# Transformer block: GLA and latent attention, MLP, gating, pooling, attention, FFNs

A Trainium2 kernel in Tile, and a series of changes to it. Each change is traced through the code, then its result is given.

The kernel runs seven stages over 512 tokens with 1024 features; the residual stays in SBUF as eight `x` tiles, and each stage adds to it. Python generators (`spawn`, `drive`) decide the order in which instructions are issued, and a cost model (`Pace`) with the conditions `room` and `has` paces them. Weights come as units through three `ws` slots and are split into high and low parts in four `wh` and four `wl` slots; `mm3` multiplies with three matmuls, so activations too are kept as pairs made by `hilo`. Most working tiles share the 64 slots of tag `s2`, and the eight PSUM banks share tag `ps`, counted by `bank` and `free`. Tile places the semaphores and gives a tile its slot at its first write.

## The inputs

The reference program's inputs, by name, type and shape:

~~~text
x: float32 [1, 512, 1024]
p: float32 [1, 1, 512, 256]
positions: int32 [1, 512]
attn_norm: float32 [1, 1024]
w_in: float32 [1, 1024, 1968]
gla_gate_w2: float32 [1, 16, 256]
gla_gate_b: float32 [1, 256]
gla_out_norm: float32 [1, 128]
mla_q_norm: float32 [1, 256]
mla_w_uq: float32 [1, 256, 768]
mla_kv_norm: float32 [1, 128]
mla_w_ukv: float32 [1, 128, 1024]
qk_norm_q: float32 [1, 96]
qk_norm_k: float32 [1, 96]
w_out: float32 [1, 1024, 1024]
mlp_norm: float32 [1, 1024]
w_mlp_up: float32 [1, 1024, 4096]
w_mlp_down: float32 [1, 4096, 1024]
ple_norm: float32 [1, 1024]
w_ple_gate: float32 [1, 1024, 1024]
b_ple_gate: float32 [1, 1024]
w_ple_proj: float32 [1, 256, 1024]
mix_norm_2: float32 [2, 1024]
ffn_norm_2: float32 [2, 1024]
pool_w_2: float32 [1, 4, 256, 256]
pool_b_2: float32 [1, 1024]
pool_scale_2: float32 [1, 1024]
attn_wqkv_2: float32 [1, 1024, 3072]
attn_q_norm_2: float32 [1, 64]
attn_k_norm_2: float32 [1, 64]
attn_rel_bias_2: float32 [1, 16, 513]
attn_wo_2: float32 [1, 1024, 1024]
ffn_w_gate_2: float32 [2, 1024, 2816]
ffn_w_val_2: float32 [2, 1024, 2816]
ffn_conv_w_2: float32 [2, 3, 2816]
ffn_conv_b_2: float32 [2, 2816]
ffn_w_out_2: float32 [2, 2816, 1024]
~~~

## The kernel

This version passes the check below. Parts that the changes do not touch are left out, as marked.

~~~python
from contextlib import ExitStack
import numpy as np
import concourse.bass as bass
import concourse.tile as tile
from concourse import mybir
from concourse._compat import with_exitstack
F32 = mybir.dt.float32
F32R = mybir.dt.float32r
I32 = mybir.dt.int32
AF = mybir.ActivationFunctionType
OP = mybir.AluOpType
AX = mybir.AxisListType
P = 128
T = 512
NT = T // P
DM = 1024
KD = DM // P
FF1 = 4096
FF2 = 2816
EPS = 1e-6
NEG = -1e30
LEVELS = (64, 32, 16, 8, 4, 2, 1)
WINDOWS = (2, 4, 8, 16)
PW = 144
TWO_PI = 6.283185307179586
RC1 = 6.28125
RC2 = 0.00193500518798828125
RC3 = TWO_PI - RC1 - RC2
MAGIC = 12582912.0
def groups(n):
    k = -(-n // 8)
    size = [n // k + (i < n % k) for i in range(k)]
    at, out = 0, []
    for s in size:
        out.append(list(range(at, at + s)))
        at += s
    return out
G1 = groups(FF1 // P)
G2 = groups(FF2 // P)
COLS = {}
ncol = 0
for _name, _n in (
    ("attn_norm", 8), ("mlp_norm", 8), ("ple_norm", 8), ("b_ple", 8), ("mix0", 8), ("mix1", 8), ("ffn0", 8),
    ("ffn1", 8), ("pool_b", 8), ("pool_s", 8), ("q_norm", 2), ("kv_norm", 1), ("mla_gq", 1), ("mla_gk", 1),
    ("att_gq", 1), ("att_gk", 1), ("cw0", 66), ("cw1", 66), ("cb0", 22), ("cb1", 22),
):
    COLS[_name] = ncol
    ncol += _n
class Pace:
    def __init__(self):
        self.free = dict.fromkeys(("tensor", "vector", "scalar", "gpsimd", "sync"), 0.0)
        self.ready, self.open, self.banks, self.table = {}, {}, [0.0] * 8, None
        self.mine, self.step = set(), 0
    def allot(self, tile):
        self.ready[tile.tensor.name] = self.banks.pop(0)
        self.open[tile.tensor.name] = (0, 0.0)
    def give_up(self, n):
        for name in sorted(self.open, key=lambda k: self.open[k][0])[-n:]:
            self.banks.append(self.open.pop(name)[1])
    @staticmethod
    def size(x):
        return int(np.prod(x.shape[1:]))
    def note(self, engine, op, args, kw):
        aps = [x for x in list(args) + list(kw.values()) if hasattr(x, "tensor") and hasattr(x, "free_size")]
        outs = aps[:1] + ([kw["accum_out"]] if kw.get("accum_out") is not None else [])
        ins = aps[1:] + (aps[:1] if op == "copy_predicated" else [])
        n, m = self.size(outs[0]), max([self.size(x) for x in ins], default=0)
        if engine == "tensor":
# ... lines 69 to 103 left out
    def __init__(self, pace, name, real):
        self.pace, self.name, self.real = pace, name, real
    def __getattr__(self, op):
        call = getattr(self.real, op)
        def issue(*args, **kw):
            self.pace.note(self.name, op, args, kw)
            return call(*args, **kw)
        return issue
class Engines:
    def __init__(self, pace, nc):
        for name in pace.free:
            setattr(self, name, Engine(pace, name, getattr(nc, name)))
class Norm:
    def __init__(self, gain):
        self.gain, self.xs, self.acc, self.count = gain, [None] * KD, None, 0
        self.ms = self.r = self.R = None
    def has(self, k):
        return lambda: self.xs[k] is not None
    def has_r(self):
        return self.r is not None
    def has_row(self):
        return self.R is not None
class Block:
    NS, N3, NSM = 64, 8, 48
    NW, NL = 4, 3
    AHEAD_M, AHEAD_A = (1, 1), (3, 2)
    SLACK = 0.1
    ROOM = 5
    PM, PG = 2, 3
    DEC, SCT = 1, 2
    HELP = 0.0
    def __init__(self, ctx, tc, a):
        self.pace = Pace()
        self.tc, self.nc, self.a = tc, Engines(self.pace, tc.nc), a
        self.sp = ctx.enter_context(tc.tile_pool(name="sp", bufs=1))
        self.pp = ctx.enter_context(tc.tile_pool(name="pp", bufs=1, space=bass.MemoryType.PSUM))
# ... lines 140 to 145 left out
    def spawn(self, gen, prio):
        self.issued += 1
        self.tasks.append([(prio, self.issued), gen, None])
        self.step(self.tasks[-1])
    def step(self, task):
        try:
            task[2] = next(task[1])
        except StopIteration:
            self.tasks = [u for u in self.tasks if u is not task]
    def drive(self):
        ready = self.pace.ready
        while self.tasks:
# ... lines 158 to 162 left out
            if not able:
                if any(callable(t[2]) and t[2]() for t in self.tasks):
                    continue
                assert not self.tasks, "tasks wait for each other"
                return
            now = self.pace.free["tensor"] + self.SLACK
            best = min([(t[0], t) for at, t in able if at <= now], default=None, key=lambda e: e[0])
            self.step(best[1] if best else min(able, key=lambda e: (e[0], e[1][0]))[1])
    def has(self, what):
        return lambda: what in self.done
    def room(self, most=None):
        most = self.ROOM if most is None else most
        return lambda: self.banks <= most
    def slot(self, name, dt=F32, shape=(P, T)):
        return self.sp.tile(list(shape), dt, tag="s2", bufs=self.NS, name=name)
    def slot3(self, name, dt=F32, shape=(P, 768)):
        return self.sp.tile(list(shape), dt, tag="s3", bufs=self.N3, name=name)
    def small(self, name, n, dt=F32):
        return self.sp.tile([P, 16], dt, tag="sm", bufs=self.NSM, name=name)[:, :n]
    def bank(self, name):
        self.banks += 1
        assert self.banks <= 8
        t = self.pp.tile([P, T], F32, tag="ps", bufs=8, name=name)
        self.pace.allot(t)
        return t
    def free(self, n=1):
        self.banks -= n
        self.pace.give_up(n)
    def col(self, name, i=0, rows=slice(0, P)):
        c = COLS[name] + i
        return self.cols[rows, c:c + 1]
    def load_units(self, most=None):
        while self.n_load < min(self.n_split + self.NL, len(self.units)) and (most is None or self.n_load < most):
            src, cols = self.units[self.n_load]
            t = self.sp.tile([P, 1024], F32, tag="ws", bufs=self.NL, name="ws")
# ... lines 198 to 200 left out
    def split_unit(self):
# ... lines 202 to 205 left out
        h = self.sp.tile([P, 1024], F32R, tag="wh", bufs=self.NW, name="wh")
        l = self.sp.tile([P, 1024], F32R, tag="wl", bufs=self.NW, name="wl")
# ... lines 208 to 216 left out
    def splitter(self):
        while self.n_split < len(self.units):
            yield lambda: self.n_split - self.n_free < self.NW
            self.load_units()
            yield [self.loaded[self.n_split]] + ([self.freed_by[self.n_split - self.NW]] if self.n_split >= self.NW else [])
            self.split_unit()
    def unit(self, *shape):
        n = self.n_use
        self.n_use += 1
        yield lambda: n in self.ready_units
        cols = self.units[n][1]
        assert cols == shape[0] * shape[1], (cols, shape)
        self.got = tuple(t[:, :cols].rearrange("p (k n) -> p k n", k=shape[0]) for t in self.ready_units.pop(n))
    def used(self, ps):
        self.freed_by.append(ps)
        self.freed.append(self.pace.ready[ps.tensor.name])
        self.n_free += 1
# ... lines 234 to 239 left out
    def mm3(self, out, a, b, start, stop):
        mm = self.nc.tensor.matmul
        mm(out, a[0], b[0], start=start, stop=False, skip_group_check=True)
        mm(out, a[0], b[1], start=False, stop=False, skip_group_check=True)
        mm(out, a[1], b[0], start=False, stop=stop, skip_group_check=True)
    def hilo(self, name, src, scale=None, rows=P, cols=T):
        nc = self.nc
        h, l = self.slot(name + "h", F32R), self.slot(name + "l", F32R)
        hh, ll = h[:rows, :cols], l[:rows, :cols]
        if scale is None:
            nc.scalar.activation(hh, src, AF.Copy)
            nc.vector.tensor_sub(ll, src, hh.bitcast(F32))
        else:
            nc.scalar.activation(hh, src, AF.Copy, scale=scale)
            nc.vector.scalar_tensor_tensor(ll, src, scale, hh.bitcast(F32), op0=OP.mult, op1=OP.subtract)
        return h, l
    def power(self, name, src, n):
        out = self.small(name, n)
        self.nc.gpsimd.tensor_tensor(out, src, self.mhalf[:, :n], op=OP.pow)
        return out
    def fm(self, ps, unit, acts, at=0, n=None):
        n = n or unit[0].shape[1]
        for k in range(n):
# ... lines 263 to 279 left out
    def prep(self, norm, d, x, row=True):
        yield [x]
        norm.xs[d] = self.hilo("xs", x, scale=self.col(norm.gain, d))
        self.square(norm, x, row)
# ... lines 284 to 294 left out
    def stats(self, norm, row):
# ... lines 296 to 303 left out
        norm.ms = self.small("ms", NT)
        nc.vector.tensor_scalar(norm.ms, ps[:, :NT], 1.0 / DM, EPS, op0=OP.mult, op1=OP.add)
        self.free()
        norm.r = self.power("r", norm.ms, NT)
        if not row:
            return
        yield [norm.r]
        dg = self.slot("dg")
        for j in range(NT):
            nc.vector.tensor_scalar(dg[:, j * P:(j + 1) * P], self.ident, norm.r[:, j:j + 1], None, op0=OP.mult)
        yield self.room(7)
        yield [dg]
        ps = self.bank("psr")
        nc.tensor.matmul(ps, self.ones, dg, start=True, stop=True)
        R = self.slot("R")
        nc.scalar.activation(R, ps, AF.Copy)
        self.free()
        norm.R = R
    def add_to(self, m, ps, after):
        yield [ps]
        self.nc.vector.tensor_add(self.x[m], self.x[m], ps)
        self.free()
        after(m)
    def units_mix(self):
        a = self.a
        u = [(a["w_ckv"][0], 1024), (a["w_cq"][0], 1024), (a["w_cq"][1], 1024), (a["w_misc"][0], 512)]
        u += [(a["w_gqk"][i], 1024) for i in range(4)]
        u += [(a["w_gv"][i], 1024) for i in range(4)] + [(a["w_gr"][i], 1024) for i in range(4)]
        u += [(a["w_out"][i], 1024) for i in range(8)]
        return u
    def mix_start(self, norm):
        nc, a = self.nc, self.a
        xin = []
        def load(d):
            t = self.slot("xin")
            nc.sync.dma_start(t, a["xT"][d])
            xin.append(t)
        def split(d):
            norm.xs[d] = self.hilo("xs", xin[d], scale=self.col(norm.gain, d))
        load(0)
        load(1)
        self.load_units(1)
        for d in range(2, KD):
            load(d)
        self.load_units(2)
        nc.sync.dma_start(self.ident, a["c_ident"])
        self.load_units(3)
        split(0)
        split(1)
        self.split_unit()
        for d in range(2, KD):
            split(d)
        self.split_unit()
        for d in range(KD):
            self.square(norm, xin[d], late=False)
        self.split_unit()
        self.wu_in = []
        for src, n in [(a["w_ukv"][0][:, i * 512:(i + 1) * 512], 512) for i in range(2)] + [
                (a["w_uq"][g][:, k * 384:(k + 1) * 384], 384) for g in range(2) for k in range(2)]:
            t = self.slot("wu")
            nc.sync.dma_start(t[:, :n], src)
            self.wu_in.append((t, n))
        self.gla_m = [self.slot(f"gm{i}", F32R) for i in range(3)]
        tmp = []
        for i, n in enumerate((512, 384, 256)):
            t = self.slot("gmf")
            nc.sync.dma_start(t[:, :n], a["c_decay"][:, 512 * i:512 * i + n] if i < 2 else a["c_decay"][:, 896:1152])
            tmp.append((i, n, t))
        self.mask = self.slot("mask", I32)
        nc.sync.dma_start(self.mask[:, :448], a["c_mask"])
        self.rows = self.slot("rows")
        nc.sync.dma_start(self.rows[:, :192], a["g_rows"].partition_broadcast(P))
        self.w2 = self.rows[:, 192:448]
        nc.sync.dma_start(self.w2[32:49], a["gate_w2"])
        pi, inv = self.small("pi", NT, I32), self.small("inv", 16)
        nc.sync.dma_start(pi, a["pos"])
        nc.sync.dma_start(inv, a["c_freq"].partition_broadcast(P))
        def later():
            yield lambda: norm.count == KD
            yield [t for _, _, t in tmp] + [self.rows, pi, inv]
            for i, n, t in tmp:
                nc.vector.tensor_copy(self.gla_m[i][:, :n], t[:, :n])
            self.gkc = self.small("gkc", 1)
            nc.vector.tensor_mul(self.gkc[:96], self.col("mla_gq", rows=slice(0, 96)),
                                 self.col("mla_gk", rows=slice(0, 96)))
            yield from self.rope_tables(pi, inv)
        return later()
# ... lines 391 to 463 left out
    def rotate(self, out, src, tab, j, n):
        v = self.nc.vector
        C, S = (t[:, j] if j is not None else t for t in tab)
# ... lines 467 to 469 left out
        if j is not None:
            C = C[:, None, :].to_broadcast([P, n, 32])
            S = S[:, None, :].to_broadcast([P, n, 32])
# ... lines 473 to 476 left out
    def mla(self, norm):
# ... lines 478 to 575 left out
        for pr in range(4):
            yield lambda: pr in self.heads
            yield from self.attend(pr, lambda k, h, pr=pr: vm[k][:, (2 * pr + h) * 64:(2 * pr + h + 1) * 64],
                                   lambda t, pr=pr: qscale[t][:, 2 * pr:2 * pr + 2], None, "m", *self.AHEAD_M)
    def attend(self, pr, vals, scale, bias, name, ahead, scored):
        nc, v, s = self.nc, self.nc.vector, self.nc.scalar
        qk = self.heads.pop(pr)
# ... lines 583 to 646 left out
        def finish():
            yield lambda: count[1] == NT
            yield [ob]
            self.att[pr] = self.hilo("om", ob)
            self.free()
# ... lines 652 to 659 left out
        def finish(i, ps):
            yield norm.has_row
            yield [ps, norm.R]
            t = self.slot("gqk")
            if i < 2:
                v.scalar_tensor_tensor(t, ps, 0.125, norm.R, op0=OP.mult, op1=OP.mult)
            else:
                v.tensor_mul(t, ps, norm.R)
            self.free()
            (self.gq if i < 2 else self.gk)[i % 2] = t
# ... lines 670 to 677 left out
    def gla_values(self, norm):
        v, s = self.nc.vector, self.nc.scalar
        for which in range(2):
            dst = [self.slot("vg" if which == 0 else "gg") for j in range(NT)]
            for g in range(2):
# ... lines 683 to 685 left out
                for j in range(NT):
                    s.activation(dst[j][:, g * 256:(g + 1) * 256], pss[j // 2][:, (j % 2) * 256:(j % 2 + 1) * 256],
                                 AF.Copy if which == 0 else AF.Silu, scale=norm.r[:, j:j + 1])
                self.free(2)
            if which == 0:
                self.vg = dst
                self.done.add("v")
            else:
                self.gg = dst
                for t in dst:
                    v.tensor_mul(t.rearrange("p (h i) -> p h i", h=4), t.rearrange("p (h i) -> p h i", h=4),
                                 self.rows[:, None, :128].to_broadcast([P, 4, 128]))
                self.done.add("g")
    def gla(self):
        nc, v, s = self.nc, self.nc.vector, self.nc.scalar
        yield lambda: self.gl is not None
        la, zs = [], []
        for b in range(2):
            yield self.room(6)
            yield [self.gl, self.w2]
            ps = self.bank("pz")
            for c in range(2):
                j = 2 * b + c
                nc.tensor.matmul(ps[:, c * 256:(c + 1) * 256], self.gl[32:49, j * P:(j + 1) * P], self.w2[32:49],
                                 start=True, stop=True, skip_group_check=True)
            yield [ps]
            na, z = self.slot("na"), self.slot("lz")
            s.activation(na, ps, AF.Abs)
            v.tensor_scalar(z, ps, 0.0, None, op0=OP.min)
            self.free()
            zs.append((na, z))
        for na, z in zs:
            s.activation(na, na, AF.Exp, scale=-1.0)
        for na, z in zs:
            s.activation(na, na, AF.Ln, bias=self.ones[:, :1])
        for na, z in zs:
            yield [na, z]
            v.tensor_sub(z, z, na)
            yield [z]
            h, l = self.slot("lah", F32R), self.slot("lal", F32R)
            s.activation(h, z, AF.Copy, scale=1.0 / 16)
            v.scalar_tensor_tensor(l, z, 1.0 / 16, h.bitcast(F32), op0=OP.mult, op1=OP.subtract)
            la.append((h, l))
        del zs, na, z
        self.gl = None
        yield lambda: None not in self.gq + self.gk
        qk = []
        for ft in range(2):
            t = self.slot("qk")
            v.tensor_mul(t, self.gq[ft], self.gk[ft])
            qk.append(t)
        yield self.room(7)
        yield qk
        pd = self.bank("pd")
        for ft in range(2):
            for j in range(NT):
                nc.tensor.matmul(pd[:, 4 * j + 2 * ft:4 * j + 2 * ft + 2], qk[ft][:, j * P:(j + 1) * P], self.halves,
                                 start=True, stop=True, skip_group_check=True)
        diag = self.small("diag", 16)
        v.tensor_copy(diag, pd[:, :16])
        self.free()
        del qk
        dec, sct, out = {}, {}, []
        qpad = [[self.slot("gqt") for i in range(2)] for ft in range(2)]
        for ft in range(2):
            for i in range(2):
                nc.gpsimd.memset(qpad[ft][i], 0.0)
        def decays():
            for j in range(NT):
                js = slice(j * P, (j + 1) * P)
                yield lambda: len(dec) < self.DEC
                got = []
                for ft in range(2):
                    h, l = (t[:, (j % 2) * 256 + ft * P:(j % 2) * 256 + ft * P + P] for t in la[j // 2])
                    es = []
                    for i, n in enumerate((512, 384, 256)):
                        yield self.room(7)
                        yield [h, l, self.gla_m[i]]
                        ps = self.bank("pe")
                        nc.tensor.matmul(ps[:, :n], h, self.gla_m[i][:, :n], start=True, stop=False)
                        nc.tensor.matmul(ps[:, :n], l, self.gla_m[i][:, :n], start=False, stop=True)
                        e = self.slot("dec")
                        s.activation(e[:, :n], ps[:, :n], AF.Exp)
                        self.free()
                        es.append(e)
                    q, k = self.gq[ft][:, js], self.gk[ft][:, js]
                    qq, kk = qpad[ft], []
                    for i, n in enumerate((4, 3)):
                        yield [es[i]]
                        ev = es[i][:, :n * P].rearrange("p (l t) -> p l t", l=n)
                        b = self.slot("gkt")
                        nc.gpsimd.tensor_mul(b[:, :n * P].rearrange("p (l t) -> p l t", l=n), ev,
                                             k[:, None, :].to_broadcast([P, n, P]))
                        kk.append(b)
                        for l_ in range(n):
                            hb = LEVELS[4 * i + l_]
                            ev = es[i][:, l_ * P:(l_ + 1) * P].rearrange("p (n a b) -> p n a b", a=2, b=hb)[:, :, 1, :]
                            qv = q.rearrange("p (n a b) -> p n a b", a=2, b=hb)[:, :, 1, :]
                            for c in range(2):
                                rs = slice(c * 64, c * 64 + 64)
                                dst = qq[i][rs, l_ * P + c * 64:l_ * P + c * 64 + 64].rearrange("p (n b) -> p n b", b=hb)
                                v.tensor_mul(dst, ev[rs], qv[rs])
                    yield [es[2]]
                    c = self.slot("gcd")
                    v.tensor_mul(c[:, :P], es[2][:, :P], q)
                    v.tensor_mul(c[:, P:2 * P], es[2][:, P:2 * P], k)
                    v.tensor_copy(c[:, 2 * P:2 * P + 1], es[2][:, P - 1:P])
                    got.append((qq, kk, c))
                dec[j] = got
        def scores():
            for j in range(NT):
                yield lambda: j in dec and len(sct) < self.SCT
                sc = self.slot("sct")
                sc4 = sc.rearrange("p (f c t) -> p f c t", f=2, c=2)
                v.tensor_mul(sc.rearrange("p (h t) -> p h t", h=4), self.ident[:, None, :].to_broadcast([P, 4, P]),
                             diag[:, 4 * j:4 * j + 4, None].to_broadcast([P, 4, P]))
                for l0 in (0, 4):
                    ls = range(l0, min(l0 + 4, 7))
                    for ft in range(2):
                        qq, kk, _ = dec[j][ft]
                        yield self.room(6)
                        yield [qq[l0 // 4], kk[l0 // 4]]
                        ps = self.bank("plv")
                        for l in ls:
                            cs = slice((l - l0) * P, (l - l0 + 1) * P)
                            nc.tensor.matmul(ps[:, cs], kk[l0 // 4][:, cs], qq[l0 // 4][:, cs], start=True, stop=True,
                                             skip_group_check=True)
                        for l in ls:
                            hb = LEVELS[l]
                            at = (l - l0) * P
                            mk = self.mask[:, l * 64:(l + 1) * 64].rearrange("p (n b) -> p n b", b=hb)
                            n = 64 // hb
                            v.copy_predicated(
                                sc4[:, ft].rearrange("p c (n a b) -> p c n a b", a=2, b=hb)[:, :, :, 1, :],
                                mk[:, None].to_broadcast([P, 2, n, hb]),
                                ps[:, at:at + P].rearrange("p (c n b) -> p c n b", c=2, b=hb))
                        self.free()
                sct[j] = sc
        def finish(j, po):
            js = slice(j * P, (j + 1) * P)
            yield self.has("g")
            yield [po]
            sq = self.slot("osq")
            s.activation(sq, po, AF.Square)
            yield [sq]
            ss = self.small("oss", 4)
            v.tensor_reduce(ss, sq.rearrange("p (h i) -> p h i", h=4), axis=AX.X, op=OP.add)
            v.tensor_scalar(ss, ss, 1.0 / 128, EPS, op0=OP.mult, op1=OP.add)
            ro = self.power("ro", ss, 4)
            yield [ro]
            on = self.slot("on")
            for hd in range(4):
                hs = slice(hd * P, (hd + 1) * P)
                v.scalar_tensor_tensor(on[:, hs], po[:, hs], ro[:, hd:hd + 1], self.gg[j][:, hs], op0=OP.mult, op1=OP.mult)
            yield self.room(7)
            yield [on]
            if self.og is None:
                self.og = [(self.slot("ogh", F32R), self.slot("ogl", F32R)) for h in range(4)]
            ps = self.bank("pot")
            for hd in range(4):
                nc.tensor.transpose(ps[:, hd * P:(hd + 1) * P], on[:, hd * P:(hd + 1) * P], self.ident)
            for hd in range(4):
                s.activation(self.og[hd][0][:, js], ps[:, hd * P:(hd + 1) * P], AF.Copy)
            for hd in range(4):
                v.tensor_sub(self.og[hd][1][:, js], ps[:, hd * P:(hd + 1) * P], self.og[hd][0][:, js].bitcast(F32))
            self.free()
            out.append(j)
            if len(out) == NT:
                self.done.add("gla")
# ... lines 855 to 859 left out
        for j in range(NT):
# ... lines 861 to 886 left out
            if j + 1 < NT:
# ... lines 888 to 905 left out
                state = new
    def part_out(self, acts, after=lambda m: None):
        n = len(acts)
        for u in range(n):
            yield from self.unit(8, 128)
            unit = self.got
            for i in range(8 // n):
                yield self.room()
                ps = self.bank("pw")
                yield from self.fm(ps, unit, acts, i * n, n)
                if i == 8 // n - 1:
                    self.used(ps)
                self.spawn(self.add_to(8 // n * u + i, ps, after), 0)
    def load_x(self, name):
        tiles = [self.slot(name) for d in range(KD)]
        for d in range(KD):
            self.nc.sync.dma_start(tiles[d], self.a["xT"][d])
        return tiles
    def mix(self, norm, after):
# ... lines 925 to 940 left out
            self.used(ps)
            self.spawn(self.latent(i, ps, norm), 0)
        yield from self.gla_inputs(norm)
        yield norm.has_r
        yield from self.gla_values(norm)
        norm.xs = unit = None
        self.x = self.load_x("x")
        yield lambda: None not in self.att[:2]
        yield from self.part_out(self.att[:2])
        yield self.has("gla")
        yield from self.part_out(self.og)
        yield lambda: None not in self.att
        yield from self.part_out(self.att[2:], after)
        self.att = self.og = self.gg = self.vg = self.gq = self.gk = None
    def units_mlp(self):
        a = self.a
        ups = [[(a["w_up"][i], 1024) for i in g] for g in G1]
        downs = [[(a["w_down"][gi * 8 + m], len(g) * 128) for m in range(KD)] for gi, g in enumerate(G1)]
        return self.weave(ups, downs)
    @staticmethod
    def weave(ups, downs):
        out = list(ups[0])
        for i in range(1, len(ups)):
            out += ups[i] + downs[i - 1]
        return out + downs[-1]
    def down(self, acts, after):
        for m in range(KD):
            yield from self.unit(len(acts), 128)
            unit = self.got
            yield self.room()
            ps = self.bank("pdn")
            yield from self.fm(ps, unit, acts)
            self.used(ps)
            self.spawn(self.add_to(m, ps, after), 0)
    def product(self, norm, name, finish):
        yield from self.unit(8, 128)
        unit = self.got
        yield self.room()
        ps = self.bank(name)
        yield from self.fm(ps, unit, norm.xs)
        self.used(ps)
        self.spawn(finish(ps), 0)
    def mlp(self, norm, after):
        v, s = self.nc.vector, self.nc.scalar
        def finish(acts, i, ps):
            yield norm.has_row
            yield [ps, norm.R]
            t = self.slot3("ht")[:, :T]
            v.scalar_tensor_tensor(t, ps, 0.0, norm.R, op0=OP.max, op1=OP.mult)
            self.free()
            yield [t]
            s.activation(t, t, AF.Square)
            acts[i] = self.hilo("h", t)
        pend = None
        for gi, g in enumerate(G1):
            acts = [None] * len(g)
            for i in range(len(g)):
                yield from self.product(norm, "pup", lambda ps, acts=acts, i=i: finish(acts, i, ps))
            if gi == len(G1) - 1:
                norm.xs = None
                self.spawn(self.load_p(), 5)
            if pend is not None:
                yield from self.down(pend, lambda m: None)
            pend = acts
        yield from self.down(pend, after)
    def units_ple(self):
        a = self.a
        u = [(a["w_proj"][0], 1024), (a["w_proj"][1], 1024)]
        return u + [(a["w_gate1"][i], 1024) for i in range(8)]
    def load_p(self):
        self.ph = [None] * 2
        for d in range(2):
            t = self.slot("pin")
            self.nc.sync.dma_start(t, self.a["pT"][d])
            yield [t]
            self.ph[d] = self.hilo("ph", t)
    def ple(self, norm, after):
        v, s = self.nc.vector, self.nc.scalar
        proj = [None] * KD
        def keep(m, ps):
            yield [ps]
            proj[m] = self.slot("proj")
            s.activation(proj[m], ps, AF.Copy)
            self.free()
        for u in range(2):
            yield from self.unit(8, 128)
            unit = self.got
            for m in range(4):
                yield self.room()
                ps = self.bank("ppj")
                yield from self.fm(ps, unit, self.ph, 2 * m, 2)
                if m == 3:
                    self.used(ps)
                self.spawn(keep(4 * u + m, ps), 0)
        self.ph = None
        def finish(m, ps):
            yield norm.has_row
            yield [ps, norm.R]
            t = self.slot3("gt")[:, :T]
            v.tensor_mul(t, ps, norm.R)
            self.free()
            yield [t]
            s.activation(t, t, AF.Sigmoid, bias=self.col("b_ple", m))
            yield [t]
            v.tensor_mul(t, t, proj[m])
            v.tensor_add(self.x[m], self.x[m], t)
            proj[m] = None
            after(m)
        for m in range(KD):
            yield from self.product(norm, "pgt", lambda ps, m=m: finish(m, ps))
        norm.xs = None
    def units_pool(self):
        return [(self.a["w_pool"][i], 1024) for i in range(2)]
    def pool(self, norm, after):
        nc, v, s = self.nc, self.nc.vector, self.nc.scalar
        pm = []
        for i in range(3):
            t = self.slot("pm")
            pm.append(t)
            nc.sync.dma_start(t[:, :3 * PW], self.a["c_pool"][i])
        def pmat(g, first):
            c = 2 * g + (1 if first else 0)
            return pm[c // 3][:, (c % 3) * PW:(c % 3 + 1) * PW]
# ... lines 1064 to 1068 left out
        def keep(g, b, ps):
            yield [ps]
            for c in range(2):
                s.activation(us[2 * b + c][g // 2][:, (g % 2) * 256:(g % 2 + 1) * 256], ps[:, c * 256:(c + 1) * 256], AF.Copy)
            self.free()
            kept[0] += 1
# ... lines 1075 to 1098 left out
        def finish(m, ps):
            yield [ps]
            t = self.slot3("pt")[:, :T]
            s.activation(t, ps, AF.Identity, scale=self.col("pool_s", m), bias=sb[:, m:m + 1])
            self.free()
            yield [t]
            v.tensor_add(self.x[m], self.x[m], t)
            after(m)
# ... lines 1107 to 1115 left out
    def units_ffn(self, L):
        a = self.a
        ups = [sum(([(a[f"w_fg{L}"][i], 1024), (a[f"w_fv{L}"][i], 1024)] for i in g), []) for g in G2]
        downs = [[(a[f"w_fo{L}_{gi}"][m], len(g) * 128) for m in range(KD)] for gi, g in enumerate(G2)]
        return self.weave(ups, downs)
    def ffn(self, L, norm, after):
        v, s = self.nc.vector, self.nc.scalar
        cw = [lambda i, t=t: self.col(f"cw{L}", t * 22 + i) for t in range(3)]
# ... lines 1124 to 1160 left out
    def units_att(self):
# ... lines 1162 to 1166 left out
        return u + [(a["w_o"][i], 1024) for i in range(8)]
    def attention(self, norm, after):
        nc, v, s = self.nc, self.nc.vector, self.nc.scalar
        self.att, self.qk, self.va, self.heads, self.free_heads = [None] * 8, {}, {}, {}, 2
# ... lines 1171 to 1209 left out
        def keep(g, b, ps):
            yield norm.has_r
            if not ex:
                ex.append(self.small("aex", NT))
                v.tensor_scalar(ex[0], norm.ms, 64.0 * EPS, None, op0=OP.mult)
            yield [ps, norm.r]
            t = self.slot("aqkv")
            for c in range(2):
                cs = slice(c * 256, (c + 1) * 256)
                s.activation(t[:, cs], ps[:, cs], AF.Copy, scale=norm.r[:, 2 * b + c:2 * b + c + 1])
            self.free()
            self.va[g, b] = t
        def pairs():
# ... lines 1223 to 1229 left out
            for pr in range(8):
                bias, ahead = ahead, load(pr + 1) if pr < 7 else None
                yield bias
                for e in bias:
                    nc.gpsimd.memset(e[:64, T - 64:], NEG)
                yield lambda: pr in self.heads and (pr // 2, 0) in self.va and (pr // 2, 1) in self.va
                yield from self.attend(
                    pr, lambda k, h, pr=pr: self.va[pr // 2, k // 2][:, (k % 2) * 256 + (pr % 2 * 2 + h) * 64:][:, :64],
                    lambda t, pr=pr: self.qk[pr // 2, 0, t // 2][1][:, (t % 2) * 4 + pr % 2 * 2:][:, :2], bias, "a", *self.AHEAD_A)
        self.spawn(heads(), 2)
        self.spawn(pairs(), 2)
# ... lines 1241 to 1247 left out
        norm.xs = None
        yield lambda: None not in self.att[:4]
        yield from self.part_out(self.att[:4])
        yield lambda: None not in self.att[:6]
        yield from self.part_out(self.att[4:6])
        yield lambda: None not in self.att
        yield from self.part_out(self.att[6:], after)
        self.att = self.va = self.qk = None
    STAGES = ("mix", "mlp", "ple", "pool", "ffn0", "att", "ffn1")
    GAIN = dict(mix="attn_norm", mlp="mlp_norm", ple="ple_norm", pool="mix0", ffn0="ffn0", att="mix1", ffn1="ffn1")
    def everything(self, stages):
        nc, a = self.nc, self.a
        units = dict(mix=self.units_mix, mlp=self.units_mlp, ple=self.units_ple, pool=self.units_pool,
                     ffn0=lambda: self.units_ffn(0), att=self.units_att, ffn1=lambda: self.units_ffn(1))
        for st in stages:
            self.units += units[st]()
        self.freed, self.freed_by = [], []
        self.cols = self.sp.tile([P, ncol], F32, tag="cols", name="cols")
        nc.sync.dma_start(self.cols, a["cols"])
        self.ident = self.sp.tile([P, P], F32, tag="ident", name="ident")
        self.ones = self.sp.tile([P, P], F32, tag="ones", name="ones")
        nc.vector.memset(self.ones, 1.0)
        self.halves = self.sp.tile([P, 2], F32, tag="halves", name="halves")
        nc.vector.memset(self.halves, 0.0)
        for c in range(2):
            nc.vector.memset(self.halves[c * 64:(c + 1) * 64, c:c + 1], 1.0)
        self.mhalf = self.sp.tile([P, 8], F32, tag="mhalf", name="mhalf")
        nc.vector.memset(self.mhalf, -0.5)
        warm = self.small("warm", 1)
        nc.scalar.activation(warm, self.ones[:, :1], AF.Copy)
        self.spawn(self.main(stages), 9)
        self.drive()
    def main(self, stages):
        run = dict(mix=self.mix, mlp=self.mlp, ple=self.ple, pool=self.pool, att=self.attention,
                   ffn0=lambda *x: self.ffn(0, *x), ffn1=lambda *x: self.ffn(1, *x))
        rows = dict(pool=False, att=False)
        norm = Norm(self.GAIN[stages[0]])
        if stages[0] != "mix":
            self.nc.sync.dma_start(self.ident, self.a["c_ident"])
            self.x = self.load_x("x")
            self.spawn(self.splitter(), 0)
            for d in range(KD):
                self.spawn(self.prep(norm, d, self.x[d], rows.get(stages[0], True)), 0)
            if stages[0] == "ple":
                self.spawn(self.load_p(), 0)
        for i, st in enumerate(stages):
            if i + 1 < len(stages):
                nxt = Norm(self.GAIN[stages[i + 1]])
                row = rows.get(stages[i + 1], True)
                def after(m, nxt=nxt, row=row):
                    self.spawn(self.prep(nxt, m, self.x[m], row), 0)
            else:
                nxt = None
                def after(m):
                    self.nc.sync.dma_start(self.a["out"][m], self.x[m])
            yield from run[st](norm, after)
            norm = nxt
@with_exitstack
def block_kernel(ctx: ExitStack, tc: tile.TileContext, arrays, stages=Block.STAGES):
    Block(ctx, tc, arrays).everything(stages)
def pack_fm(w, kts):
    k, m = w.shape
    t = w.reshape(k // P, P, m // P, P)[kts]
    return np.ascontiguousarray(t.transpose(2, 1, 0, 3)).reshape(m // P, P, len(kts) * P)
def pack_tm(w, n=512, ks=2):
    k, m = w.shape
    t = w.reshape(k // (ks * P), ks, P, m // n, n)
    return np.ascontiguousarray(t.transpose(3, 0, 2, 1, 4)).reshape(-1, P, ks * n)
def pack_parts(w, parts):
    out = []
    for kts in parts:
        t, n = pack_fm(w, kts), 8 // len(kts)
        out.append(t.reshape(-1, n, P, len(kts) * P).transpose(0, 2, 1, 3).reshape(-1, P, 8 * P))
    return np.ascontiguousarray(np.concatenate(out))
def decay_matrix():
    j, i = np.arange(P)[:, None], np.arange(P)[None, :]
# ... lines 1324 to 1346 left out
def columns(v):
    return v.reshape(-1, P).T
def lay_out(x, p, positions, attn_norm, w_in, gla_gate_w2, gla_gate_b, gla_out_norm, mla_q_norm, mla_w_uq, mla_kv_norm,
            mla_w_ukv, qk_norm_q, qk_norm_k, w_out, mlp_norm, w_mlp_up, w_mlp_down, ple_norm, w_ple_gate, b_ple_gate,
            w_ple_proj, mix_norm_2, ffn_norm_2, pool_w_2, pool_b_2, pool_scale_2, attn_wqkv_2, attn_q_norm_2,
            attn_k_norm_2, attn_rel_bias_2, attn_wo_2, ffn_w_gate_2, ffn_w_val_2, ffn_conv_w_2, ffn_conv_b_2, ffn_w_out_2):
    o = {}
    f = np.float32
    o["xT"] = np.ascontiguousarray(x[0].T).reshape(KD, P, T)
    o["pT"] = np.ascontiguousarray(p[0, 0].T).reshape(2, P, T)
    o["pos"] = np.ascontiguousarray(positions[0].reshape(NT, P).T)
    w = w_in[0]
    gq, gk, gv, gl, gr, cq, ckv, kr = np.split(w, np.cumsum([256, 256, 512, 16, 512, 256, 128]), axis=1)
    all8 = list(range(8))
    o["w_ckv"], o["w_cq"] = pack_fm(ckv, all8), pack_fm(cq, all8)
    misc = np.concatenate([kr, gl, np.zeros((DM, 16), f)], 1)
    o["w_misc"] = np.ascontiguousarray(misc.reshape(8, P, 64).transpose(1, 0, 2)).reshape(1, P, 512)
    o["w_gqk"] = np.concatenate([pack_fm(gq, all8), pack_fm(gk, all8)])
    o["w_gv"], o["w_gr"] = pack_tm(gv, 256, 4), pack_tm(gr, 256, 4)
    ukv = mla_w_ukv[0].reshape(P, 8, 2, 64).transpose(0, 2, 1, 3)
    o["w_ukv"] = np.ascontiguousarray(ukv).reshape(1, P, 1024)
    o["w_uq"] = np.ascontiguousarray(mla_w_uq[0].reshape(2, P, 2, 384).transpose(2, 1, 0, 3)).reshape(2, P, 768)
    o["gate_w2"] = np.concatenate([gla_gate_w2[0], gla_gate_b[0][None]], 0)
    o["g_rows"] = np.concatenate([gla_out_norm[0], qk_norm_q[0, 64:], qk_norm_k[0, 64:]])
    o["c_freq"] = (f(10000.0) ** (-np.arange(0, 32, 2, dtype=f) / f(32))).astype(f)
    o["w_out"] = pack_parts(w_out[0], [[4, 5], [0, 1, 2, 3], [6, 7]])
    o["w_up"] = pack_fm(w_mlp_up[0], all8)
    o["w_down"] = np.concatenate([pack_fm(w_mlp_down[0], g) for g in G1])
    o["w_gate1"] = pack_fm(w_ple_gate[0], all8)
    proj = pack_fm(w_ple_proj[0], [0, 1])
    o["w_proj"] = np.ascontiguousarray(proj.reshape(2, 4, P, 256).transpose(0, 2, 1, 3)).reshape(2, P, 1024)
    o["w_pool"] = np.ascontiguousarray(pool_w_2[0].reshape(2, 2, 2, P, 256).transpose(0, 3, 1, 2, 4)).reshape(2, P, 1024)
    for L in range(2):
        o[f"w_fg{L}"], o[f"w_fv{L}"] = pack_fm(ffn_w_gate_2[L], all8), pack_fm(ffn_w_val_2[L], all8)
        for gi, g in enumerate(G2):
            o[f"w_fo{L}_{gi}"] = pack_fm(ffn_w_out_2[L], g)
    q, k, v = np.split(attn_wqkv_2[0], 3, axis=1)
    o["w_q"], o["w_k"], o["w_v"] = pack_tm(q, 256, 4), pack_tm(k, 256, 4), pack_tm(v, 256, 4)
# ... lines 1385 to 1391 left out
    for name, val in (
# ... lines 1393 to 1395 left out
        ("mla_gq", c96[0]), ("mla_gk", c96[1]), ("att_gq", np.tile(attn_q_norm_2[0], 2)),
        ("att_gk", np.tile(attn_k_norm_2[0], 2)), ("cw0", ffn_conv_w_2[0].reshape(-1)), ("cw1", ffn_conv_w_2[1].reshape(-1)),
# ... lines 1398 to 1407 left out
def kernel(**inputs):
# ... lines 1409 to 1413 left out
    for name, a in laid.items():
        arrays[f"in_{name}"] = a
        aps[name] = nc.dram_tensor(f"in_{name}", a.shape, mybir.dt.from_np(a.dtype), kind="ExternalInput").ap()
    aps["out"] = nc.dram_tensor("out_0_dram", (KD, P, T), F32, kind="ExternalOutput").ap()
# ... lines 1418 to 1423 left out
~~~

## The check

Each version is built for the chip and then run in the instruction-level simulator with its race detector on. The run must end, and the outputs must be finite and agree with the reference within bounds. A version can fail by a data race (a PSUM bank conflict among them), a semaphore race, a deadlock, NaN or inf, wrong values, a read of memory that it has not written, or a refusal by the build. The simulator fills memory that was never written with NaN and refuses most reads of bytes that still belong to an earlier tile. Tile gives a tile its slot at its first write; tiles of one tag take their slots in the order in which the code first writes them, while other ready work may be reordered; a deadlock over slots is found when the kernel is built.

## Change 1, to the kernel above

~~~diff
--- before.py
+++ after.py
@@ -699,7 +699,7 @@
     def gla(self):
         nc, v, s = self.nc, self.nc.vector, self.nc.scalar
         yield lambda: self.gl is not None
-        la, zs = [], []
+        la = []
         for b in range(2):
             yield self.room(6)
             yield [self.gl, self.w2]
@@ -708,25 +708,19 @@
                 j = 2 * b + c
                 nc.tensor.matmul(ps[:, c * 256:(c + 1) * 256], self.gl[32:49, j * P:(j + 1) * P], self.w2[32:49],
                                  start=True, stop=True, skip_group_check=True)
-            yield [ps]
-            na, z = self.slot("na"), self.slot("lz")
+            na = self.slot("na")
             s.activation(na, ps, AF.Abs)
-            v.tensor_scalar(z, ps, 0.0, None, op0=OP.min)
-            self.free()
-            zs.append((na, z))
-        for na, z in zs:
             s.activation(na, na, AF.Exp, scale=-1.0)
-        for na, z in zs:
             s.activation(na, na, AF.Ln, bias=self.ones[:, :1])
-        for na, z in zs:
-            yield [na, z]
-            v.tensor_sub(z, z, na)
+            yield [na]
+            z = self.slot("lz")
+            v.scalar_tensor_tensor(z, ps, 0.0, na, op0=OP.min, op1=OP.subtract)
+            self.free()
             yield [z]
             h, l = self.slot("lah", F32R), self.slot("lal", F32R)
             s.activation(h, z, AF.Copy, scale=1.0 / 16)
             v.scalar_tensor_tensor(l, z, 1.0 / 16, h.bitcast(F32), op0=OP.mult, op1=OP.subtract)
             la.append((h, l))
-        del zs, na, z
         self.gl = None
         yield lambda: None not in self.gq + self.gk
         qk = []
~~~

The change rewrites the gate loop of `gla` so that each half runs `Abs`, `Exp`, `Ln` and one fused min-and-subtract straight from `ps`, and drops `zs` and the closing `del`. Two things are to be checked: whether the `s2` slots suffice with the last `na` and `z` still bound in `gla`'s frame, and whether `ps` keeps its bank until the fused read is issued.

Each half now writes four `s2` tiles: `na`, `z`, `h` and `l`. `na` is last read by the fused `scalar_tensor_tensor`, `z` by the one that writes `l`, and no instruction after the loop touches either. Tile's release of a tile depends on the instructions that access it, and a name left bound adds none. Even if both halves overlap, two `na` and two `z` are live, the four that the old loops held together.

`ps` is still taken after `self.room(6)`, and each half takes one bank, holds it across one yield and gives it back with one `self.free()`, as before. Its two readers, `Abs` and the fused read, are both issued before `self.free()`. The only yield between them, `yield [na]`, names a tile already issued and waits on no other task's condition.

The fused read needs `na` after `Ln`, which follows `Abs`, so ScalarE has left the bank by then. It has one PSUM input, `ps`, beside `na` in SBUF. With `op0=OP.min` and `op1=OP.subtract` it writes min(ps, 0) − na, the value that `tensor_scalar` and `tensor_sub` formed in two steps.

Verdict: it passes the check.

Result: the version passed the check.

## Change 2, to the kernel above

This one passes the check and is taken as given; later changes start from it.

~~~diff
--- before.py
+++ after.py
@@ -27,16 +27,16 @@
 RC2 = 0.00193500518798828125
 RC3 = TWO_PI - RC1 - RC2
 MAGIC = 12582912.0
-def groups(n):
-    k = -(-n // 8)
+def groups(n, most):
+    k = -(-n // most)
     size = [n // k + (i < n % k) for i in range(k)]
     at, out = 0, []
     for s in size:
         out.append(list(range(at, at + s)))
         at += s
     return out
-G1 = groups(FF1 // P)
-G2 = groups(FF2 // P)
+G1 = groups(FF1 // P, 6)
+G2 = groups(FF2 // P, 8)
 COLS = {}
 ncol = 0
 for _name, _n in (
@@ -329,8 +329,8 @@
         u = [(a["w_ckv"][0], 1024), (a["w_cq"][0], 1024), (a["w_cq"][1], 1024), (a["w_misc"][0], 512)]
         u += [(a["w_gqk"][i], 1024) for i in range(4)]
         u += [(a["w_gv"][i], 1024) for i in range(4)] + [(a["w_gr"][i], 1024) for i in range(4)]
-        u += [(a["w_out"][i], 1024) for i in range(8)]
-        return u
+        out = [(a["w_out"][i], 1024) for i in range(8)]
+        return u + out[:2] + (self.units_project() if self.early else []) + out[2:]
     def mix_start(self, norm):
         nc, a = self.nc, self.a
         xin = []
@@ -947,6 +947,8 @@
         self.x = self.load_x("x")
         yield lambda: None not in self.att[:2]
         yield from self.part_out(self.att[:2])
+        if self.early:
+            yield from self.project()
         yield self.has("gla")
         yield from self.part_out(self.og)
         yield lambda: None not in self.att
@@ -955,7 +957,7 @@
     def units_mlp(self):
         a = self.a
         ups = [[(a["w_up"][i], 1024) for i in g] for g in G1]
-        downs = [[(a["w_down"][gi * 8 + m], len(g) * 128) for m in range(KD)] for gi, g in enumerate(G1)]
+        downs = [[(a[f"w_down{gi}"][m], len(g) * 128) for m in range(KD)] for gi, g in enumerate(G1)]
         return self.weave(ups, downs)
     @staticmethod
     def weave(ups, downs):
@@ -998,15 +1000,15 @@
                 yield from self.product(norm, "pup", lambda ps, acts=acts, i=i: finish(acts, i, ps))
             if gi == len(G1) - 1:
                 norm.xs = None
-                self.spawn(self.load_p(), 5)
             if pend is not None:
                 yield from self.down(pend, lambda m: None)
             pend = acts
         yield from self.down(pend, after)
     def units_ple(self):
         a = self.a
-        u = [(a["w_proj"][0], 1024), (a["w_proj"][1], 1024)]
-        return u + [(a["w_gate1"][i], 1024) for i in range(8)]
+        return [(a["w_gate1"][i], 1024) for i in range(8)]
+    def units_project(self):
+        return [(self.a["w_proj"][i], 1024) for i in range(2)]
     def load_p(self):
         self.ph = [None] * 2
         for d in range(2):
@@ -1014,13 +1016,13 @@
             self.nc.sync.dma_start(t, self.a["pT"][d])
             yield [t]
             self.ph[d] = self.hilo("ph", t)
-    def ple(self, norm, after):
-        v, s = self.nc.vector, self.nc.scalar
+    def project(self):
+        self.spawn(self.load_p(), 5)
         proj = [None] * KD
         def keep(m, ps):
             yield [ps]
             proj[m] = self.slot("proj")
-            s.activation(proj[m], ps, AF.Copy)
+            self.nc.scalar.activation(proj[m], ps, AF.Copy)
             self.free()
         for u in range(2):
             yield from self.unit(8, 128)
@@ -1032,7 +1034,10 @@
                 if m == 3:
                     self.used(ps)
                 self.spawn(keep(4 * u + m, ps), 0)
-        self.ph = None
+        self.ph, self.proj = None, proj
+    def ple(self, norm, after):
+        v, s = self.nc.vector, self.nc.scalar
+        proj, self.proj = self.proj, None
         def finish(m, ps):
             yield norm.has_row
             yield [ps, norm.R]
@@ -1259,6 +1264,9 @@
         nc, a = self.nc, self.a
         units = dict(mix=self.units_mix, mlp=self.units_mlp, ple=self.units_ple, pool=self.units_pool,
                      ffn0=lambda: self.units_ffn(0), att=self.units_att, ffn1=lambda: self.units_ffn(1))
+        self.early = "mix" in stages and "ple" in stages
+        if "ple" in stages and not self.early:
+            self.units += self.units_project()
         for st in stages:
             self.units += units[st]()
         self.freed, self.freed_by = [], []
@@ -1288,8 +1296,8 @@
             self.spawn(self.splitter(), 0)
             for d in range(KD):
                 self.spawn(self.prep(norm, d, self.x[d], rows.get(stages[0], True)), 0)
-            if stages[0] == "ple":
-                self.spawn(self.load_p(), 0)
+        if "ple" in stages and not self.early:
+            yield from self.project()
         for i, st in enumerate(stages):
             if i + 1 < len(stages):
                 nxt = Norm(self.GAIN[stages[i + 1]])
@@ -1371,7 +1379,8 @@
     o["c_freq"] = (f(10000.0) ** (-np.arange(0, 32, 2, dtype=f) / f(32))).astype(f)
     o["w_out"] = pack_parts(w_out[0], [[4, 5], [0, 1, 2, 3], [6, 7]])
     o["w_up"] = pack_fm(w_mlp_up[0], all8)
-    o["w_down"] = np.concatenate([pack_fm(w_mlp_down[0], g) for g in G1])
+    for gi, g in enumerate(G1):
+        o[f"w_down{gi}"] = pack_fm(w_mlp_down[0], g)
     o["w_gate1"] = pack_fm(w_ple_gate[0], all8)
     proj = pack_fm(w_ple_proj[0], [0, 1])
     o["w_proj"] = np.ascontiguousarray(proj.reshape(2, 4, P, 256).transpose(0, 2, 1, 3)).reshape(2, P, 1024)
~~~

## Change 3, on top of change 2

~~~diff
--- before.py
+++ after.py
@@ -27,16 +27,16 @@
 RC2 = 0.00193500518798828125
 RC3 = TWO_PI - RC1 - RC2
 MAGIC = 12582912.0
-def groups(n, most):
-    k = -(-n // most)
+def groups(n):
+    k = -(-n // 8)
     size = [n // k + (i < n % k) for i in range(k)]
     at, out = 0, []
     for s in size:
         out.append(list(range(at, at + s)))
         at += s
     return out
-G1 = groups(FF1 // P, 6)
-G2 = groups(FF2 // P, 8)
+G1 = groups(FF1 // P)
+G2 = groups(FF2 // P)
 COLS = {}
 ncol = 0
 for _name, _n in (
@@ -957,7 +957,7 @@
     def units_mlp(self):
         a = self.a
         ups = [[(a["w_up"][i], 1024) for i in g] for g in G1]
-        downs = [[(a[f"w_down{gi}"][m], len(g) * 128) for m in range(KD)] for gi, g in enumerate(G1)]
+        downs = [[(a["w_down"][gi * 8 + m], len(g) * 128) for m in range(KD)] for gi, g in enumerate(G1)]
         return self.weave(ups, downs)
     @staticmethod
     def weave(ups, downs):
@@ -1379,8 +1379,7 @@
     o["c_freq"] = (f(10000.0) ** (-np.arange(0, 32, 2, dtype=f) / f(32))).astype(f)
     o["w_out"] = pack_parts(w_out[0], [[4, 5], [0, 1, 2, 3], [6, 7]])
     o["w_up"] = pack_fm(w_mlp_up[0], all8)
-    for gi, g in enumerate(G1):
-        o[f"w_down{gi}"] = pack_fm(w_mlp_down[0], g)
+    o["w_down"] = np.concatenate([pack_fm(w_mlp_down[0], g) for g in G1])
     o["w_gate1"] = pack_fm(w_ple_gate[0], all8)
     proj = pack_fm(w_ple_proj[0], [0, 1])
     o["w_proj"] = np.ascontiguousarray(proj.reshape(2, 4, P, 256).transpose(0, 2, 1, 3)).reshape(2, P, 1024)
~~~

The change returns the MLP to groups of eight with a single concatenated `w_down`, leaving the projection early in `mix`. Two things are to be checked: whether the 64 `s2` slots hold `proj`, `x`, `norm.xs`, `norm.R` and two groups of `acts` at once during `mlp`, and whether `w_down[gi * 8 + m]` names the block that `pack_fm` laid out for each group.

`G1` is now four groups of eight. While group 1's up products run, later readers keep these `s2` tiles: eight `x`, eight `proj` that only `ple` reads, `norm.R`, eight `norm.xs` pairs that groups 2 and 3 still multiply, and group 0's eight pairs in `pend`: 8 + 8 + 1 + 16 + 16 = 49. Group 1's pairs add sixteen, 65 in all for `NS` = 64. Its eighth `h` takes the last slot; the eighth `l`, first written by `nc.vector.tensor_sub(ll, src, hh.bitcast(F32))`, finds none.

Only `pend` can go back, after `down` has used eight weight units. Three `ws` slots and four `wh`/`wl` pairs carry seven, so a further load waits for a split to empty a `ws`. The generators decide the order in which instructions are issued, and work behind the waiting subtract stays there, a weight split's low part included where `split_unit`, whose body is left out, forms it on VectorE as `hilo` does. The subtract waits for `down`, `down` for weights, and the weights for the subtract.

`pack_fm` lays out eight blocks per group, so `w_down[gi * 8 + m]` names the right one. The slots alone stop the build.

Verdict: it deadlocks.

Result: the version deadlocked.

~~~text
DeadlockException: Deadlock detected!
Tile ws_4007 (needed by I-4008, InstDMACopy from kernel.py::110) is waiting for a slot of tag 'ws' (without tag= or offset=, a tile's tag is its name) of pool 'sp' (bufs=3); all of that tag's slots are held by ws_3887, ws_3927, ws_3967.
[cut]
~~~

## Change 4, on top of change 2

~~~diff
--- before.py
+++ after.py
@@ -726,7 +726,6 @@
             s.activation(h, z, AF.Copy, scale=1.0 / 16)
             v.scalar_tensor_tensor(l, z, 1.0 / 16, h.bitcast(F32), op0=OP.mult, op1=OP.subtract)
             la.append((h, l))
-        del zs, na, z
         self.gl = None
         yield lambda: None not in self.gq + self.gk
         qk = []
@@ -753,7 +752,7 @@
         def decays():
             for j in range(NT):
                 js = slice(j * P, (j + 1) * P)
-                yield lambda: len(dec) < self.DEC
+                yield lambda: len(dec) < 1
                 got = []
                 for ft in range(2):
                     h, l = (t[:, (j % 2) * 256 + ft * P:(j % 2) * 256 + ft * P + P] for t in la[j // 2])
@@ -794,7 +793,7 @@
                 dec[j] = got
         def scores():
             for j in range(NT):
-                yield lambda: j in dec and len(sct) < self.SCT
+                yield lambda: j in dec and len(sct) < 2
                 sc = self.slot("sct")
                 sc4 = sc.rearrange("p (f c t) -> p f c t", f=2, c=2)
                 v.tensor_mul(sc.rearrange("p (h t) -> p h t", h=4), self.ident[:, None, :].to_broadcast([P, 4, P]),
@@ -814,11 +813,9 @@
                             hb = LEVELS[l]
                             at = (l - l0) * P
                             mk = self.mask[:, l * 64:(l + 1) * 64].rearrange("p (n b) -> p n b", b=hb)
-                            n = 64 // hb
-                            v.copy_predicated(
-                                sc4[:, ft].rearrange("p c (n a b) -> p c n a b", a=2, b=hb)[:, :, :, 1, :],
-                                mk[:, None].to_broadcast([P, 2, n, hb]),
-                                ps[:, at:at + P].rearrange("p (c n b) -> p c n b", c=2, b=hb))
+                            for c in range(2):
+                                v.copy_predicated(sc4[:, ft, c].rearrange("p (n a b) -> p n a b", a=2, b=hb)[:, :, 1, :], mk,
+                                                  ps[:, at + c * 64:at + c * 64 + 64].rearrange("p (n b) -> p n b", b=hb))
                         self.free()
                 sct[j] = sc
         def finish(j, po):
~~~

The change removes `del zs, na, z` from `gla`, writes the `dec` and `sct` limits as literals, and splits each `copy_predicated` into one per 64-column half. Two things are to be checked: whether the `s2` slots suffice while `zs`, `na` and `z` stay bound beside the early projection's tiles, and whether the two halves cover the same `sc4`, `mk` and `ps` elements as the single call.

`zs` lists two `na` and two `z`. A `na` is last touched by `v.tensor_sub(z, z, na)`, a `z` by the `scalar_tensor_tensor` that writes `l`; both stand before the removed `del`. Tile's release of a tile depends on the instructions that access it, so names that stay bound hold none of the four slots. Nothing is added beside the two `pin` tiles, two `ph` pairs and eight `proj` tiles of `project`. The class sets `DEC, SCT = 1, 2`, so the literals admit one `dec` and two `sct` entries, the limits of the version it starts from.

The single call wrote `sc4[:, ft]` as [P, 2, n, hb] with n = 64 // hb, repeated `mk` over `c`, and read 128 columns of `ps` as (c n b). For each `c` the new call writes the `a` = 1 part of `sc4[:, ft, c]`, n × hb = 64 elements, under the same 64 mask columns, from `ps` columns `at + c * 64` to `at + c * 64 + 64`. The two calls cover the 128 columns once and write disjoint parts of `sc`; `self.free()` follows both.

Verdict: it passes the check.

Result: the version passed the check.
